# A change to a kernel

A Trainium2 kernel in Tile. Each change is traced through the code before it is run; then its result is given, and at the end why.

## The inputs

From the reference program:

~~~python
D_MODEL = 1024
BATCH = 1
SEQ = 2048
DEPTH = 1
PLE_DIM = 256
MIX_WIDTH = D_MODEL
NORM_EPS = 1e-6
D_FF = 4 * D_MODEL
GLA_WIDTH = MIX_WIDTH // 2
GLA_HEADS = 4
GLA_DV = GLA_WIDTH // GLA_HEADS
GLA_DK = GLA_DV // 2
GLA_KEY_WIDTH = GLA_HEADS * GLA_DK
GLA_GATE_RANK = 16
GLA_GATE_NORMALIZER = 16.0
GLA_CONV = 4
GLA_CHUNK = 64
GLA_COLS = 2 * GLA_KEY_WIDTH + 2 * GLA_WIDTH + GLA_GATE_RANK
GLA_SPLITS = (GLA_KEY_WIDTH, 2 * GLA_KEY_WIDTH, 2 * GLA_KEY_WIDTH + GLA_WIDTH, 2 * GLA_KEY_WIDTH + 2 * GLA_WIDTH)
RWKV_WIDTH = MIX_WIDTH - GLA_WIDTH
RWKV_HEAD = 64
RWKV_HEADS = RWKV_WIDTH // RWKV_HEAD
RWKV_DECAY_RANK = 32
RWKV_AAA_RANK = 32
RWKV_GATE_RANK = 96
RWKV_GN_EPS = 64e-5
RWKV_COLS = 3 * RWKV_WIDTH + RWKV_DECAY_RANK + RWKV_AAA_RANK + RWKV_GATE_RANK
RWKV_SPLITS = (RWKV_WIDTH, 2 * RWKV_WIDTH, 3 * RWKV_WIDTH, 3 * RWKV_WIDTH + RWKV_DECAY_RANK, 3 * RWKV_WIDTH + RWKV_DECAY_RANK + RWKV_AAA_RANK)
D_IN = GLA_COLS + RWKV_COLS
~~~

The reference program's inputs, by name, type and shape:

~~~text
x: float32 [1, 2048, 1024]
p: float32 [1, 1, 2048, 256]
ln_mix: float32 [1, 1024]
w_in: float32 [1, 1024, 3248]
gla_conv_w: float32 [1, 4, 1024]
gla_gk_w: float32 [1, 16, 256]
gla_gk_b: float32 [1, 256]
gla_norm_g: float32 [1, 128]
rwkv_mu: float32 [1, 1696]
rwkv_w0: float32 [1, 512]
rwkv_w2: float32 [1, 32, 512]
rwkv_a0: float32 [1, 512]
rwkv_a2: float32 [1, 32, 512]
rwkv_g2: float32 [1, 96, 512]
rwkv_k_k: float32 [1, 512]
rwkv_k_a: float32 [1, 512]
rwkv_r_k: float32 [1, 8, 64]
rwkv_gn_w: float32 [1, 512]
rwkv_gn_b: float32 [1, 512]
w_out: float32 [1, 1024, 1024]
ln_mlp: float32 [1, 1024]
w_ff1: float32 [1, 1024, 4096]
w_ff2: float32 [1, 4096, 1024]
ln_ple: float32 [1, 1024]
w_ple_gate: float32 [1, 1024, 1024]
w_ple_proj: float32 [1, 256, 1024]
ln_final: float32 [1024]
~~~

## The kernel

This version passes the check below. Parts that the changes do not touch are left out, as marked.

~~~python
from contextlib import ExitStack
import concourse.bass as bass
import concourse.tile as tile
from concourse import mybir
from concourse._compat import with_exitstack
from concourse.masks import make_identity
F32 = mybir.dt.float32
F32R = mybir.dt.float32r
I32 = mybir.dt.int32
U32 = mybir.dt.uint32
AF = mybir.ActivationFunctionType
ALU = mybir.AluOpType
AX = mybir.AxisListType
PSUM = bass.MemoryType.PSUM
P = 128
S = 2048
D = 1024
KT = 8
TB = 512
NB = S // TB
FF = 4096
FG = 8
AHEAD = 1
FETCH = 4
QF = 14
QS = 0.7
ZF = 5
ZS = 0.5
MF = 10
MS = 1
TAIL = 2
R_STEPS = 26
G_STEPS = 9
EPS = 1e-6
GN_EPS = 64e-5
DECAY = 0.6065306597126334
RSQRT_MAGIC = 0x5F3759DF
VEC_COLS = {}
# ... lines 39 to 46 left out
NV = _n
GLA_Q, GLA_K, GLA_V, GLA_G = 0, 2, 4, 8
RW_R, RW_K, RW_V = 12, 16, 20
NZ = 24
@with_exitstack
def tile_hybrid_block(ctx: ExitStack, tc: tile.TileContext, a: dict, out: bass.AP):
    nc = tc.nc
    V, A, G, T = nc.vector, nc.scalar, nc.gpsimd, nc.tensor
    const = ctx.enter_context(tc.tile_pool(name="const", bufs=1))
    sb = ctx.enter_context(tc.tile_pool(name="sb", bufs=1))
    ps = ctx.enter_context(tc.tile_pool(name="ps", bufs=1, space=PSUM))
    counter = [0]
    stage = ["c"]
    def st(shape, tag, bufs, dtype=F32):
        counter[0] += 1
        return sb.tile(shape, dtype, tag=tag, bufs=bufs, name=f"{stage[0]}.{tag}_{counter[0]}")
    def pt(tag, bufs, n=512):
        counter[0] += 1
        t = ps.tile([P, 512], F32, tag=tag, bufs=bufs, name=f"{stage[0]}.{tag}_{counter[0]}")
        return t[:, :n] if n < 512 else t
    def g2(n=TB):
        return st([P, 520], "g2", 10)[:, :n]
    def ht(n=TB, dtype=F32):
        return st([P, 520], "h", 8, dtype)[:, :n]
    def cx(n=TB, dtype=F32):
        return st([P, 520], "x", 32, dtype)[:, :n]
    def gx(n=512):
        return pt("gx", 4, n)
    def ct(shape, name, dtype=F32):
        return const.tile(shape, dtype, tag=name, name=name)
    def ld(dst, src):
        nc.sync.dma_start(dst, src)
    vec = ct([P, NV], "vec")
    ld(vec, a["vec"])
    def vc(name, i=0):
        lo, _ = VEC_COLS[name]
        return vec[:, lo + i : lo + i + 1]
    def vr(name):
        lo, hi = VEC_COLS[name]
        return vec[:, lo:hi]
    ident = ct([P, P], "ident")
    make_identity(nc, ident)
# ... lines 89 to 105 left out
    for half in range(2):
        for q in range(4):
            m = mask[64 * half : 64 * half + 64, 64 * q : 64 * q + 64]
            G.affine_select(
                out=m, in_=m, pattern=[[1, 64]], base=0 if q in (0, 3) else -1,
                channel_multiplier=-1, compare_op=ALU.is_ge, fill=0.0,
            )
    LEVELS = (16, 8, 4, 2, 1)
    lmask = {}
    def level_mask(s):
        def f():
            m = g2(64)
            G.memset(m, 1.0)
            G.affine_select(
                out=m, in_=m, pattern=[[-2 * s, 64 // s], [0, s]], base=0,
                channel_multiplier=1, compare_op=ALU.is_ge, fill=0.0,
            )
            G.affine_select(
                out=m, in_=m, pattern=[[2 * s, 64 // s], [0, s]], base=s - 1,
                channel_multiplier=-1, compare_op=ALU.is_ge, fill=0.0,
            )
            lmask[s] = ct([P, 64], f"lm{s}", U32)
            V.tensor_copy(lmask[s], m)
        return f
    convh = ct([P, 32], "convh")
    V.tensor_scalar(convh, vr("conv"), 0.5, None, ALU.mult)
    omu = ct([P, 14], "omu")
    V.tensor_scalar(omu, vr("mu"), -1.0, 1.0, ALU.mult, ALU.add)
    w0h = ct([P, 4], "w0h")
    V.tensor_scalar(w0h, vr("w0"), 0.5, None, ALU.mult)
    a0h = ct([P, 4], "a0h")
    V.tensor_scalar(a0h, vr("a0"), 0.5, None, ALU.mult)
    kah = ct([P, 4], "kah")
    V.tensor_scalar(kah, vr("k_a"), 0.5, None, ALU.mult)
    ka1 = ct([P, 4], "ka1")
    V.tensor_scalar(ka1, vr("k_a"), -0.5, 1.0, ALU.mult, ALU.add)
    ngh = ct([P, 1], "ngh")
    V.tensor_scalar(ngh, vr("norm_g"), 0.5, None, ALU.mult)
    w2s = cx(TB, F32R)[:96]
    a2s = cx(TB, F32R)[:96]
    gks = cx(256, F32R)[:96]
    g2h = cx(TB, F32R)[:96]
    g2l = cx(TB, F32R)[:96]
    def low_rank():
        for dst, key in ((w2s, "rwkv_w2"), (a2s, "rwkv_a2")):
            raw = g2()[:96]
            for q in range(3):
                ld(raw[32 * q : 32 * q + 32], a[key])
            V.tensor_copy(dst, raw)
            V.tensor_tensor(out=dst[64:96], in0=raw[64:96], in1=dst[64:96], op=ALU.subtract)
        raw = g2()[:96]
        G.memset(raw, 0.0)
        for q in range(3):
            ld(raw[32 * q : 32 * q + 16, :256], a["gla_gk_w"])
        V.tensor_copy(gks, raw[:, :256])
        V.tensor_tensor(out=gks[64:96], in0=raw[64:96, :256], in1=gks[64:96], op=ALU.subtract)
        raw = g2()[:96]
        ld(raw, a["rwkv_g2"])
        V.tensor_copy(g2h, raw)
        V.tensor_tensor(out=g2l, in0=raw, in1=g2h, op=ALU.subtract)
    gst = ct([P, 4, P], "gst")
    G.memset(gst, 0.0)
    qzero = [ct([P, 2, 2, 64], f"qz{x}") for x in range(2)]
    for t in qzero:
        G.memset(t, 0.0)
    rst = ct([P, 4, 64], "rst")
    G.memset(rst, 0.0)
    def dram(name, shape):
        return [tc.dram_tile(shape, F32, name=f"{name}{b}") for b in range(NB)]
    d_ar, d_bk = dram("d_ar", [P, 4, 2 * TB]), dram("d_bk", [P, 4, 2 * TB])
    d_v, d_bv, d_g = (dram(n, [P, 4, TB]) for n in ("d_v", "d_bv", "d_g"))
    d_gq, d_gk, d_gb = (dram(n, [P, 2, TB]) for n in ("d_gq", "d_gk", "d_gb"))
    d_gv, d_gg = (dram(n, [P, 4, TB]) for n in ("d_gv", "d_gg"))
    d_o = dram("d_o", [P, KT, TB])
    def rsqrt(v, n, tag):
        half = st([P, n], tag + "i", 1, I32)
        V.tensor_scalar(half, v.bitcast(I32), 1, None, ALU.logical_shift_right)
        yi = st([P, n], tag + "y", 2, I32)
        V.tensor_scalar(yi, half, -1, RSQRT_MAGIC, ALU.mult, ALU.add)
        y = yi.bitcast(F32)
        t = st([P, n], tag + "t", 1)
        for _ in range(3):
            V.tensor_tensor(out=t, in0=y, in1=y, op=ALU.mult)
            V.scalar_tensor_tensor(t, t, -0.5, v, ALU.mult, ALU.mult)
            V.scalar_tensor_tensor(y, t, 1.5, y, ALU.add, ALU.mult)
        return y
    wcount = [0]
    loaded = []
    def take_w():
        return loaded.pop(0)
    def load_w(src):
        raw = st([P, 1024], "wr", 3)
        ld(raw, src)
        parts = []
        for x in range(2):
            r = raw[:, 512 * x : 512 * x + 512]
            hi, lo = st([P, 512], "wh", 5, F32R), st([P, 512], "wl", 5, F32R)
            A.copy(hi, r)
            eng = G if wcount[0] % 2 and stage[0][0] == "z" else V
            wcount[0] += 1
            eng.tensor_tensor(out=lo, in0=r, in1=hi, op=ALU.subtract)
            parts.append((hi, lo))
        return parts
    def xt():
        return cx(TB, F32R)
    def split_x(x, gain=None, hi=None):
        hi, lo = hi or xt(), xt()
        if gain is None:
            A.copy(hi, x)
            V.tensor_tensor(out=lo, in0=x, in1=hi, op=ALU.subtract)
        else:
            A.activation(hi, x, AF.Copy, scale=gain)
            V.scalar_tensor_tensor(lo, x, gain, hi, ALU.mult, ALU.subtract)
        return hi, lo
    def mm3(acc, w, i, xs, start, stop, m=P):
        off = (i % 4) * P
        wh, wl = (t[:, off : off + m] for t in w[i // 4])
        T.matmul(acc, wh, xs[0], start=start, stop=False)
        T.matmul(acc, wh, xs[1], start=False, stop=False)
        T.matmul(acc, wl, xs[0], start=False, stop=stop)
    def thin(acc, w, x):
        for m in (0, 64):
            T.matmul(acc[m : m + 64], w[:, m : m + 64], x, start=True, stop=True)
    def panel(w, xs, m=P):
        acc = pt("mm", 4)
        for k in range(KT):
            mm3(acc[:m], w, k, xs[k], k == 0, k == KT - 1, m)
            if k == KT // 2 - 1:
                tick()
        return acc
    class Norm:
        def __init__(self):
            self.acc = None
            self.n = 0
        def add(self, h):
            if self.acc is None:
                self.acc = st([P, TB], "nacc", 2)
                A.activation(self.acc, h, AF.Square)
            else:
                sq = g2()
                A.activation(sq, h, AF.Square)
                V.tensor_tensor(out=self.acc, in0=self.acc, in1=sq, op=ALU.add)
            self.n += 1
        def rstd(self):
            self.sums()
            return self.spread()
        def sums(self):
            c = gx(4)
            for t in range(4):
                thin(c[:, t : t + 1], self.acc[:, t * P : t * P + P], ones1)
            v = st([P, 4], "nv", 2)
            V.tensor_scalar(v, c, 1.0 / D, EPS, ALU.mult, ALU.add)
            self.y = rsqrt(v, 4, "nr")
        def spread(self):
            y = self.y
            b = gx()
            for t in range(4):
                T.transpose(b[:, t * P : t * P + P], y[:, t : t + 1].to_broadcast([P, P]), ident)
            bs = st([P, TB], "nb", 2)
            A.copy(bs, b)
            return bs
    lastc = {}
    early = {}
    pcs = {}
    def z_units(b):
        units = []
        z = {}
        def fetch(k):
            while z["got"] < min(k + FETCH, KT if b == 0 else 2 * KT):
                x = g2()
                ld(x, a["xT"][b, :, z["got"] % KT, :])
                z["x"].append(x)
                z["got"] += 1
            return z["x"][k]
        def square(k):
            return lambda: z["n"].add(fetch(k))
        def rstd():
            z["n"].sums()
            pcs[b] = st([P, 4, 8], "pc", 4)
        def spread():
            z["bs"] = z["n"].spread()
        def operand(k):
            def f():
                if b == 0:
                    z["xs"].append(split_x(fetch(k), vc("ln_mix", k), hi()))
                else:
                    x = fetch(KT + k)
                    V.scalar_tensor_tensor(x, x, vc("ln_mix", k), z["bs"], ALU.mult, ALU.mult)
                    z["xs"].append(split_x(x, hi=hi()))
            return f
        z.update(n=Norm(), xs=[], x=[], got=0)
        hi = lambda: ht(TB, F32R) if b % 2 == 0 else None
        squares, operands = [square(k) for k in range(KT)], [operand(k) for k in range(KT)]
        early[b] = named(f"z{b}", operands) if b == 0 else (
            named(f"z{b}", squares + [rstd]), named(f"z{b}", [spread] + operands))
        def project(m=P):
            return panel(take_w(), z["xs"], m)
        def scaled(out, acc, m=P):
            if b == 0:
                V.tensor_tensor(out=out, in0=acc[:m], in1=z["bs"][:m], op=ALU.mult)
            else:
                A.copy(out, acc[:m])
        def normed(acc, m=P):
            if b > 0:
                return acc
            y = g2()
            scaled(y[:m], acc, m)
            return y
        def shift(y, m, mi):
            t = g2()
            A.activation(t[:m], y[:m], AF.Copy, scale=omu[:m, mi : mi + 1])
            mu = vc("mu", mi)[:m]
            V.scalar_tensor_tensor(t[:m, 1:], y[:m, 0 : TB - 1], mu, t[:m, 1:], ALU.mult, ALU.add)
            prev = lastc.get(("r", mi))
            if prev is not None:
                V.scalar_tensor_tensor(t[:m, 0:1], prev[:m], mu, t[:m, 0:1], ALU.mult, ALU.add)
            last = st([P, 1], f"lr{mi}", 2)
            A.copy(last[:m], y[:m, TB - 1 : TB])
            lastc[("r", mi)] = last
            return t
        def low_a():
# ... lines 327 to 331 left out
            def post():
# ... lines 333 to 362 left out
                for i in range(2):
                    V.tensor_tensor(out=xx[i], in0=xx[i], in1=ab[i], op=ALU.subtract)
                    for c in range(TB // P):
                        cs = slice(c * P, c * P + P)
                        V.tensor_tensor_scan(ab[i][:, cs], ones, xx[i][:, cs], 0.0, ALU.mult, ALU.add)
                    nc.sync.dma_start(d_gb[b][:, i], ab[i])
            return post
        def low_b():
            acc = project(96)
            def post():
# ... lines 373 to 378 left out
                for p in range(4):
# ... lines 380 to 385 left out
                    A.copy(g, pg)
                    nc.sync.dma_start(d_g[b][:, p], g)
            return post
        c8 = lambda t: t.rearrange("p (c t) -> p c t", t=64)
        m4 = lambda t: t.rearrange("p (m c t) -> p m c t", c=2, t=64)
        def rw_k(p):
            def f():
                k = shift(normed(project()), P, RW_K - RW_R + p)
                cols = slice(p * P, p * P + P)
                kq = g2()
                A.activation(kq, k, AF.Square, scale=vc("k_k", p))
                def post():
                    sp = gx(8)
                    for t in range(4):
                        thin(sp[:, 2 * t : 2 * t + 2], kq[:, t * P : t * P + P], bo2)
                    v = st([P, 8], "rnv", 1)
                    V.tensor_scalar(v, sp, 1e-24, None, ALU.max)
                    iv = rsqrt(v, 8, "rr")
                    ib = g2()
                    V.tensor_copy(ib.rearrange("p (t e) -> p t e", e=64), iv.unsqueeze(2).to_broadcast([P, 8, 64]))
                    pa = gx()
                    T.matmul(pa, a2s[:, cols], z["as"], start=True, stop=True)
                    an = g2()
                    A.activation(an, pa, AF.Tanh, bias=a0h[:, p : p + 1], scale=0.5)
                    kf = g2()
                    A.activation(kf, an, AF.Identity, bias=ka1[:, p : p + 1], scale=kah[:, p : p + 1])
                    A.activation(an, an, AF.Copy, bias=-0.5, scale=-0.5)
                    V.tensor_tensor(out=kf, in0=kf, in1=k, op=ALU.mult)
                    yield
                    ivb = gx()
                    for t in range(4):
                        T.transpose(ivb[:, t * P : t * P + P], ib[:, t * P : t * P + P], ident)
                    kkn = g2()
                    V.scalar_tensor_tensor(kkn, k, vc("k_k", p), ivb, ALU.mult, ALU.mult)
                    V.tensor_tensor(out=an, in0=an, in1=kkn, op=ALU.mult)
                    z["kkn"], z["an"], z["kf"] = kkn, an, kf
                return post
            return f
        def rw_r(p):
            def f():
                r = shift(normed(project()), P, p)
                cols = slice(p * P, p * P + P)
                def post():
                    pw = gx()
                    T.matmul(pw, w2s[:, cols], z["ws"], start=True, stop=True)
                    cs = g2()
                    A.activation(cs, pw, AF.Tanh, bias=w0h[:, p : p + 1], scale=0.5)
                    A.activation(cs, cs, AF.Copy, bias=0.5, scale=0.5)
                    V.tensor_tensor_scan(cs, rst64, cs, 0.0, ALU.mult, ALU.add)
                    ep = cx(520).rearrange("p (c t) -> p c t", t=65)
                    G.memset(ep[:, :, 0:1], 1.0)
                    A.activation(ep[:, :, 1:65], c8(cs), AF.Exp, scale=-DECAY)
                    A.activation(cs, cs, AF.Exp, scale=DECAY)
                    G.tensor_copy(pcs[b][:, p, :], ep[:, :, 64])
                    e4 = ep.rearrange("p (m c) t -> p m c t", c=2)
                    for x in range(2):
                        ms, cc = slice(2 * x, 2 * x + 2), slice(4 * x, 4 * x + 4)
                        ds_ = slice(TB * x, TB * x + TB)
                        ar, bk = g2(), g2()
                        av = ar.rearrange("p (m n) -> p m n", m=2)
                        V.tensor_tensor(
                            out=av[:, :, 64:192].rearrange("p m (c t) -> p m c t", c=2),
                            in0=m4(z["kkn"])[:, ms], in1=e4[:, ms, :, 0:64], op=ALU.mult)
                        V.tensor_tensor(
                            out=av.rearrange("p m (q t) -> p m q t", q=4)[:, :, 0:4:3, :],
                            in0=m4(r)[:, ms], in1=e4[:, ms, :, 1:65], op=ALU.mult)
                        nc.sync.dma_start(d_ar[b][:, p, ds_], ar)
                        bv = bk.rearrange("p (c n) -> p c n", n=P)
                        V.tensor_tensor(out=bv[:, :, 0:64], in0=c8(z["an"])[:, cc], in1=c8(cs)[:, cc], op=ALU.mult)
                        V.tensor_tensor(out=bv[:, :, 64:128], in0=c8(z["kf"])[:, cc], in1=c8(cs)[:, cc], op=ALU.mult)
                        nc.sync.dma_start(d_bk[b][:, p, ds_], bk)
                    V.scalar_tensor_tensor(r, r, vc("r_k", p), z["kf"], ALU.mult, ALU.mult)
                    z["rk"] = r
                return post
            return f
        def rw_v(p):
            def f():
                v = shift(normed(project()), P, RW_V - RW_R + p)
                def post():
                    nc.sync.dma_start(d_v[b][:, p], v)
                    pb = gx()
                    T.matmul(pb, bones, z["rk"], start=True, stop=True)
                    bv = g2()
                    V.tensor_tensor(out=bv, in0=v, in1=pb, op=ALU.mult)
                    nc.sync.dma_start(d_bv[b][:, p], bv)
                return post
            return f
        def conv(i):
            def f():
                acc = project()
                x = cx(TB + 3)
                prev = lastc.get(("c", i))
                if prev is None:
                    G.memset(x[:, 0:3], 0.0)
                else:
                    G.tensor_copy(x[:, 0:3], prev)
                scaled(x[:, 3:], acc)
                last = st([P, 3], f"lc{i}", 2)
                G.tensor_copy(last, x[:, TB : TB + 3])
                lastc[("c", i)] = last
                o = g2()
                A.activation(o, x[:, 3:], AF.Copy, scale=convh[:, 4 * i + 3 : 4 * i + 4])
                for j in range(3):
                    V.scalar_tensor_tensor(o, x[:, j : j + TB], convh[:, 4 * i + j : 4 * i + j + 1], o, ALU.mult, ALU.add)
                th = g2()
                A.activation(th, o, AF.Tanh)
                V.scalar_tensor_tensor(th, th, 1.0, o, ALU.add, ALU.mult)
                dst = d_gq[b][:, i] if i < GLA_K else d_gk[b][:, i - GLA_K] if i < GLA_V else d_gv[b][:, i - GLA_V]
                nc.sync.dma_start(dst, th)
            return f
        def gate(i):
            def f():
                y, th = normed(project()), g2()
                A.activation(th, y, AF.Tanh, scale=0.5)
                V.scalar_tensor_tensor(th, th, 1.0, y, ALU.add, ALU.mult)
                nc.sync.dma_start(d_gg[b][:, i - GLA_G], th)
            return f
        wz = a["w_z"]
        units += [(low_a, wz[NZ]), (low_b, wz[NZ + 1])]
        for p in range(4):
            units += [(rw_k(p), wz[RW_K + p]), (rw_r(p), wz[RW_R + p]), (rw_v(p), wz[RW_V + p])]
        units += [(conv(i), wz[i]) for i in range(GLA_G)]
        units += [(gate(i), wz[i]) for i in range(GLA_G, RW_R)]
        return named(f"z{b}", units)
    def gla_units(b, j):
        js = slice(j * P, j * P + P)
        u = []
        s_ = {}
        def load():
            q, k, bb = (st([P, 2, P], n, 1) for n in ("gq", "gk", "gb"))
            ld(q, d_gq[b][:, :, js])
            ld(k, d_gk[b][:, :, js])
            ld(bb, d_gb[b][:, :, js])
            v = st([P, 4, P], "gv", 1)
            ld(v, d_gv[b][:, :, js])
            s_.update(q=q, k=k, b=bb)
            dp = gx(4)
            qk = st([P, 2, P], "gqk", 3)
            V.tensor_tensor(out=qk, in0=q, in1=k, op=ALU.mult)
            for i in range(2):
                thin(dp[:, 2 * i : 2 * i + 2], qk[:, i], bo2)
            ds = st([P, 4], "gds", 1)
            V.tensor_copy(ds, dp)
            S_ = st([P, 4, P], "gS", 1)
            V.tensor_tensor(
                out=S_, in0=ident.unsqueeze(1).to_broadcast([P, 4, P]),
                in1=ds.unsqueeze(2).to_broadcast([P, 4, P]), op=ALU.mult,
            )
            s_["S"] = S_
            bank = gx()
            for h in range(4):
                T.transpose(bank[:, h * P : h * P + P], v[:, h], ident)
            vt = st([P, 4, P], "gvt", 1)
            A.copy(vt.rearrange("p h e -> p (h e)"), bank)
            s_["vt"] = vt
        u.append(load)
        def level(levels):
            def f():
                bank = gx(256 * len(levels))
                for x, s in enumerate(levels):
                    k, q = decayed(s, fine=True)
                    for i in range(2):
                        c0 = x * 256 + i * P
                        T.matmul(bank[:, c0 : c0 + P], k[:, i], q[:, i].rearrange("p e t -> p (e t)"), start=True, stop=True)
                for x, s in enumerate(levels):
                    n = P // (2 * s)
                    V.copy_predicated(
                        s_["S"].rearrange("p g (n h s) -> p g n h s", h=2, s=s)[:, :, :, 1, :],
                        lmask[s].rearrange("p (n s) -> p n s", s=s).unsqueeze(1).to_broadcast([P, 4, n, s]),
                        bank[:, x * 256 : x * 256 + 256].rearrange("p (g n s) -> p g n s", g=4, s=s),
                    )
            return f
        def decayed(s, fine=False):
            n = P // (2 * s)
            lv = lambda t: t.rearrange("p i (n h s) -> p i n h s", h=2, s=s)
            bb, kv, qv = lv(s_["b"]), lv(s_["k"]), lv(s_["q"])
            ref = bb[:, :, :, 0, s - 1 : s].to_broadcast([P, 2, n, s])
            e = st([P, 2, P], "ge", 2)
            ev = lv(e)
            V.tensor_tensor(out=ev[:, :, :, 0], in0=ref, in1=bb[:, :, :, 0], op=ALU.subtract)
            V.tensor_tensor(out=ev[:, :, :, 1], in0=bb[:, :, :, 1], in1=ref, op=ALU.subtract)
            A.activation(e, e, AF.Exp, scale=1.0 / 16.0)
            qk = st([P, 2, P], "gqk", 3)
            if fine:
                V.tensor_tensor(out=qk, in0=s_["k"], in1=e, op=ALU.mult)
                qz = qzero[LEVELS.index(s) % 2]
                for e_ in range(2):
                    er = slice(64 * e_, 64 * e_ + 64)
                    V.tensor_tensor(
                        out=qz[er, :, e_].rearrange("p i (n s) -> p i n s", s=s), in0=qv[er, :, :, 1], in1=ev[er, :, :, 1],
                        op=ALU.mult)
                return qk, qz
            V.tensor_tensor(out=lv(qk)[:, :, :, 0], in0=kv[:, :, :, 0], in1=ev[:, :, :, 0], op=ALU.mult)
            V.tensor_tensor(out=lv(qk)[:, :, :, 1], in0=qv[:, :, :, 1], in1=ev[:, :, :, 1], op=ALU.mult)
            return qk
        def coarse():
            banks = (gx(256), gx(256))
            S_ = s_["S"].rearrange("p (i e) t -> p e i t", e=2)
            for x, s in enumerate((64, 32)):
                qk = decayed(s)
                for h in range(4):
                    i, e_ = divmod(h, 2)
                    qc = qk[64 * e_ : 64 * e_ + 64, i]
# ... lines 589 to 593 left out
                for e_ in range(2):
                    for j0 in range(0, P, 2 * s):
                        A.copy(
                            S_[j0 : j0 + s, e_, :, j0 + s : j0 + 2 * s],
                            banks[e_][j0 : j0 + s, x * P : x * P + 2 * s].rearrange("p (i t) -> p i t", i=2))
        u.append(coarse)
        for s in range(0, len(LEVELS), 2):
            u.append(level(LEVELS[s : s + 2]))
        def chunk():
            bb, vt = s_["b"], s_["vt"]
# ... lines 604 to 638 left out
            s_["o"] = o
        u.append(chunk)
        def finish():
            o = s_["o"]
# ... lines 643 to 654 left out
            sg = st([P, 4, P], "gvt", 1)
            ld(sg, d_gg[b][:, :, js])
            V.scalar_tensor_tensor(
                sg.rearrange("p h e -> p (h e)"), bank, ngh, sg.rearrange("p h e -> p (h e)"), ALU.mult, ALU.mult)
            nc.sync.dma_start(d_o[b][:, 0:4, js], sg)
        u.append(finish)
        return u
    NJ = S // P
    dlt = [tc.dram_tile([32, 32, 32], F32, name=f"dlt{x}") for x in range(NJ)]
    dtt = [tc.dram_tile([32, 32, 32], F32, name=f"dtt{x}") for x in range(NJ)]
    dtp = [tc.dram_tile([16, 32, 32], F32, name=f"dtp{x}") for x in range(NJ)]
    TT = ct([P, 8, 64], "TT")
    G.memset(TT, 0.0)
    lo, hi = slice(0, 64), slice(64, 128)
    halves = (lo, hi)
    def rwkv_units(b, j):
        js = slice(j * P, j * P + P)
# ... lines 672 to 674 left out
        def load():
            js2 = slice(j * 256, j * 256 + 256)
            we, wo, bk = (st([P, 4, 2, P], n, 1) for n in ("rwe", "rwo", "rbk"))
            f3 = lambda t: t.rearrange("z p c n -> z p (c n)")
            ld(f3(bk)[lo], d_bk[b][lo, :, js2])
            for x in range(2):
                for p in range(4):
                    ld(bk[hi, p, :, 64 * x : 64 * x + 64],
                       d_bk[b][hi, p, js2].rearrange("z (c n) -> z c n", n=P)[:, :, 64 - 64 * x : 128 - 64 * x])
            ld(f3(we)[lo], d_ar[b][lo, :, js2])
            ld(f3(wo)[hi], d_ar[b][hi, :, js2])
            v = st([P, 4, P], "rv", 1)
            ld(v, d_v[b][:, :, js])
            s_.update(we=we, wo=wo, bk=bk, v=v)
            s_["gb"] = st([P, 4, 2, P], "rgb", 1)
            s_["pe"] = st([P, 2, 4, 64], "rpe", 1)
            s_["po"] = st([P, 2, 4, 64], "rpo", 1)
        u.append(load)
        def gram(pp):
            def f():
# ... lines 695 to 712 left out
        def solve():
            gbv = s_["gb"].rearrange("z p c n -> z p (c n)")
            dl = dlt[job].rearrange("(k e p c) s t -> k e s p c t", k=2, e=2, p=4)
            for e in range(2):
                for k in range(2):
                    rows = slice(64 * e + 32 * k, 64 * e + 32 * k + 32)
                    for c in range(2):
                        co = 64 + 64 * c + 32 * k
                        nc.sync.dma_start(dl[k, e, :, :, c, :], gbv[rows, :, co : co + 32])
            lt = st([P, 32, 32], "rlt", 1)
            for r in range(4):
                ld(lt[32 * r : 32 * r + 32], dlt[job])
            s_["lt"] = lt
        def trans():
# ... lines 727 to 740 left out
            for c in range(2):
                A.copy(s_["pe"][hi, c], tv[halves[c], 0])
                V.tensor_copy(s_["po"][lo, c], tv[halves[c], 1])
        def rows(t0, t1):
            def f():
# ... lines 746 to 755 left out
                for t in range(t0, t1):
                    n, k = t // 4 + 1, slice(0 if t < 16 else 16, t + 1)
                    pr = st([P, 8, 32], "rpr", 1)
                    V.tensor_tensor(
# ... lines 760 to 771 left out
        def place():
# ... lines 773 to 775 left out
            for r in range(4):
                nc.sync.dma_start(dtt[job][:, r : r + 29 : 4, :], tt[32 * r : 32 * r + 32])
                nc.sync.dma_start(dtp[job][:, :, 8 * r : 8 * r + 8], tp[32 * r : 32 * r + 16])
            T11 = st([P, 4, 2, 32], "rT11", 1)
            dv = dtt[job].rearrange("(k e p q) s t -> k q e s p t", k=2, e=2, p=4)
            TTv = TT.rearrange("z (p e) t -> z e p t", e=2)
            for q in range(2):
                for k in range(2):
                    r0 = 64 * (1 - q) + 32 * k
                    for e in range(2):
                        ld(TTv[r0 : r0 + 32, e, :, 32 * k : 32 * k + 32], dv[k, q, e])
            dp = dtp[job].rearrange("(e p c) s t -> e s p c t", e=2, p=4)
            for e in range(2):
                ld(T11[64 * e : 64 * e + 32].rearrange("z p c t -> z (p c) t"), dp[e].rearrange("s p c t -> s (p c) t"))
            s_["T11"] = T11
        def join():
            T11 = s_["T11"]
            gbv = s_["gb"].rearrange("z p c n -> z p (c n)")
            w1s = st([P, 8, 32], "rwt", 1)
            for e in range(2):
                w1 = gx(P)
                ar = slice(64 * e, 64 * e + 32)
                for p in range(4):
                    for q in range(2):
                        r1 = 64 * (1 - q) + 32
                        co = 64 + 64 * q + 32
                        T.matmul(w1[r1 : r1 + 32, p * 32 : p * 32 + 32], gbv[ar, p, co : co + 32], T11[ar, p, q], start=True, stop=True)
                for r1 in (32, 96):
                    A.copy(
                        w1s[r1 : r1 + 32].rearrange("z (p e) (i r) -> z e p i r", e=2, r=4)[:, e],
                        w1[r1 : r1 + 32].rearrange("z (p r i) -> z p i r", p=4, r=4))
            yield
            w2 = gx(256)
            for h in range(8):
                for q in range(2):
                    r0 = 64 * (1 - q)
                    r1 = r0 + 32
                    hs = slice(h * 32, h * 32 + 32)
                    T.matmul(w2[r0 : r0 + 32, hs], w1s[r1 : r1 + 32, h], TT[r1 : r1 + 32, h, 32:64], start=True, stop=True)
            for q in range(2):
                r0 = 64 * (1 - q)
                A.copy(TT[r0 : r0 + 32, :, 32:64], w2[r0 : r0 + 32].rearrange("z (h t) -> z h t", h=8))
        hv = lambda t: t.rearrange("z (p e n) -> z e p n", e=2, n=64)
        def chain(c):
            def f():
# ... lines 821 to 824 left out
                if c == 0:
                    A.copy(P2[0][lo, 0], rst[lo])
                    A.copy(P2[1][hi, 0], rst[hi])
                    s_["y"] = st([P, 512], "ry", 1)
                xy = pt("gx", 4)
# ... lines 830 to 837 left out
                uv = ub.rearrange("z (p e) -> z p e", p=4)
                A.copy(P2[0][lo, c], uv[lo])
                V.tensor_copy(P2[1][hi, c], uv[hi])
                yield
                db = gx(256)
# ... lines 843 to 847 left out
                if c == 0:
                    V.tensor_tensor(out=P2[0][lo, 1], in0=wt[lo], in1=pcb[lo], op=ALU.mult)
                    V.tensor_tensor(out=P2[1][hi, 1], in0=wt[hi], in1=pcb[hi], op=ALU.mult)
                V.tensor_tensor(out=rst, in0=wt, in1=pcb, op=ALU.mult)
                y2 = gx(256)
                for h, p, e in heads:
                    er = halves[e]
                    T.matmul(y2[er, p * 64 : p * 64 + 64], s_["gb"][er, p, c, 64 * c : 64 * c + 64], P2[e][er, c, p], start=True, stop=True)
                for e in range(2):
                    V.tensor_tensor(
                        out=hv(s_["y"][yr])[:, e], in0=hv(xs[yr])[:, e],
                        in1=y2[halves[e]].rearrange("z (p n) -> z p n", n=64), op=ALU.add)
            return f
        def norm():
            y = s_["y"]
            y3 = y.rearrange("z (h e) -> z h e", h=8)
            mu = st([P, 8], "rmu", 1)
            V.tensor_reduce(mu, y3, AX.X, ALU.add)
            V.tensor_scalar(mu, mu, 1.0 / 64.0, None, ALU.mult)
            V.tensor_tensor(out=y3, in0=y3, in1=mu.unsqueeze(2).to_broadcast([P, 8, 64]), op=ALU.subtract)
            sq = st([P, 512], "rv", 1)
            A.activation(sq, y, AF.Square)
            v = st([P, 8], "rvv", 1)
            V.tensor_reduce(v, sq.rearrange("z (h e) -> z h e", h=8), AX.X, ALU.add)
            V.tensor_scalar(v, v, 1.0 / 64.0, GN_EPS, ALU.mult, ALU.add)
            rs = rsqrt(v, 8, "rn")
            V.tensor_tensor(out=y3, in0=y3, in1=rs.unsqueeze(2).to_broadcast([P, 8, 64]), op=ALU.mult)
            yield
            bank = gx()
            for p in range(4):
                T.transpose(bank[:, p * P : p * P + P], y[:, p * P : p * P + P], ident)
            bg = st([P, 2, 4, P], "rlt", 1)
            bv, g = bg[:, 0], bg[:, 1]
            ld(bv, d_bv[b][:, :, js])
            ld(g, d_g[b][:, :, js])
            o = st([P, 4, P], "rxs", 1)
            for p in range(4):
                A.activation(o[:, p], bank[:, p * P : p * P + P], AF.Identity, bias=vc("gn_b", p), scale=vc("gn_w", p))
            V.tensor_tensor(out=o, in0=o, in1=bv, op=ALU.add)
            V.tensor_tensor(out=o, in0=o, in1=g, op=ALU.mult)
            nc.sync.dma_start(d_o[b][:, 4:8, js], o)
        u += [gram(0), gram(1), solve, trans]
        u += [rows(1, 6), rows(6, 10), rows(10, 13), rows(13, 16), rows(16, 20), rows(20, 25), rows(25, 32)]
        u += [place, idle, join, chain(0), chain(1), norm]
        return u
    def idle():
        pass
    def chain_jobs(units, letter, b):
        for j in range(TB // P):
            for f in units(b, j):
                stage[0] = f"{letter}{b}{j}"
                g = f()
                if g is not None:
                    for _ in g:
                        yield
                        stage[0] = f"{letter}{b}{j}"
                yield
    def mix(b):
        return [
            (chain_jobs(rwkv_units, "r", b), R_STEPS * (TB // P)),
            (chain_jobs(gla_units, "g", b), G_STEPS * (TB // P)),
        ]
    H = {}
    def out_units(b):
        u = []
        s_ = {}
        def prep():
            xs = []
            for k in range(KT):
                o = g2()
                ld(o, d_o[b][:, k])
                xs.append(split_x(o))
            s_["xs"] = xs
            H[b] = {"h": [], "n": Norm(), "xs": []}
        u.append(prep)
        def f_(n):
            def f():
                x = g2()
                ld(x, a["xT"][b, :, n, :])
                acc = panel(take_w(), s_["xs"])
                h = ht()
                V.tensor_tensor(out=h, in0=x, in1=acc, op=ALU.add)
                H[b]["h"].append(h)
                H[b]["n"].add(h)
                H[b]["xs"].append(split_x(h, vc("ln_mlp", n)))
            return f
        for n in range(KT):
            u.append((f_(n), a["w_o"][n]))
        return named(f"o{b}", u)
    def ffn_units(b):
        u = []
        s_ = {}
        def prep():
            s_["xs"] = H[b]["xs"]
            H[b]["xs"] = []
        u.append(prep)
        def up(g, i):
            def f():
                acc = panel(take_w(), s_["xs"])
                first = g == 0 and i == 0
                if first:
                    H[b]["n"].sums()
                def post():
                    if first:
                        s_["bs"] = H[b]["n"].spread()
                        H[b]["n"] = Norm()
                    r = g2()
                    V.tensor_tensor(out=r, in0=acc, in1=s_["bs"], op=ALU.mult)
                    V.scalar_tensor_tensor(r, r, 0.0, r, ALU.max, ALU.mult)
                    s_.setdefault(g, [None] * FG)[i] = split_x(r)
                if g == 0 and i < 2:
                    return post
                post()
            return f
        def down(g, n):
            def f():
                acc = panel(take_w(), s_[g])
                h = H[b]["h"][n]
                V.tensor_tensor(out=h, in0=h, in1=acc, op=ALU.add)
                if g == FF // P // FG - 1:
                    H[b]["n"].add(h)
                    H[b]["xs"].append(split_x(h, vc("ln_ple", n)))
            return f
        for g in range(FF // P // FG):
            for i in range(FG):
                u.append((up(g, i), a["w_1"][g * FG + i]))
            for n in range(KT):
                u.append((down(g, n), a["w_2"][g, n]))
        return named(f"f{b}", u)
    def ple_units(b):
        u = []
        s_ = {}
        def prep():
            s_["xs"] = H[b]["xs"]
            s_["p"] = []
            for k in range(2):
                x = g2()
                ld(x, a["pT"][b, :, k, :])
                s_["p"].append(split_x(x))
        u.append(prep)
        def gated(n, acc):
            pr = pt("mm", 4)
            for k in range(2):
                mm3(pr, s_["wp"], (n % 4) * 2 + k, s_["p"][k], k == 0, k == 1)
            th = g2()
            V.tensor_tensor(out=th, in0=acc, in1=s_["bs"], op=ALU.mult)
            A.activation(th, th, AF.Tanh, scale=0.5)
            V.scalar_tensor_tensor(th, th, 1.0, pr, ALU.add, ALU.mult)
            h = H[b]["h"][n]
            V.scalar_tensor_tensor(h, th, 0.5, h, ALU.mult, ALU.add)
            H[b]["n"].add(h)
        def first():
            accs = [panel(take_w(), s_["xs"])]
            H[b]["n"].sums()
            accs.append(panel(take_w(), s_["xs"]))
            s_["bs"] = H[b]["n"].spread()
            H[b]["n"] = Norm()
            s_["wp"] = take_w()
            for n in range(2):
                gated(n, accs[n])
        def f_(n):
            def f():
                if n % 4 == 0:
                    s_["wp"] = take_w()
                gated(n, panel(take_w(), s_["xs"]))
            return f
        wg, wp = a["w_g"], a["w_p"]
        u.append((first, wg[0], wg[1], wp[0]))
        for n in range(2, KT):
            u.append((f_(n), *((wp[n // 4],) if n % 4 == 0 else ()), wg[n]))
        def fin():
            bs = H[b]["n"].rstd()
            for k in range(KT):
                h = H[b]["h"][k]
                V.scalar_tensor_tensor(h, h, vc("ln_final", k), bs, ALU.mult, ALU.mult)
                nc.sync.dma_start(out[b, :, k, :], h)
        done[b] = named(f"p{b}", [fin])
        return named(f"p{b}", u)
    done = {}
    def block(b):
        o = out_units(b)
        return o[:2] + done.get(b - 1, []) + o[2:] + ffn_units(b) + ple_units(b)
    flow = {"slot": 0, "slots": 1, "side": []}
    def tick():
        flow["slot"] += 1
        name = stage[0]
        for x in flow["side"]:
            while x[2] < x[1] and x[2] * (flow["slots"] - TAIL) < flow["slot"] * x[1]:
                next(x[0], None)
                x[2] += 1
        stage[0] = name
    def steps(post):
        g = post()
        if g is not None:
            yield from g
    def run(segments):
        srcs = [w for m, _ in segments for u in m for w in u[2]]
        got = taken = 0
        late = []
        for m, side in segments:
            flow.update(slot=0, slots=2 * sum(len(u[2]) > 0 for u in m), side=[[g, n, 0] for g, n in side])
            for name, f, w in m:
                taken += len(w)
                stage[0] = name
                while got < min(len(srcs), taken + AHEAD):
                    loaded.append(load_w(srcs[got]))
                    got += 1
                post = f()
                for x in list(late):
                    stage[0], g = x
                    if next(g, late) is late:
                        late.remove(x)
                if post is not None:
                    late.append((name, steps(post)))
                if w:
                    tick()
            for x in flow["side"]:
                for _ in x[0]:
                    pass
    def named(name, units):
        units = [u if isinstance(u, tuple) else (u,) for u in units]
        return [(name, u[0], u[1:]) for u in units]
    z = [z_units(b) for b in range(NB)]
    def weave(units, first, step, extra):
        extra, at, got = list(extra), first, []
        for i, u in enumerate(units):
            got.append(u)
            while extra and i >= at:
                got.append(extra.pop(0))
                at += step
        return got + extra
    def ahead(units, b):
        n = len(units)
        return weave(weave(units, n - ZF, ZS, early[b][1]), n - QF, QS, early[b][0])
    masks = named("c", [level_mask(s) for s in LEVELS])
    run([
        (early[0] + z[0][:1] + named("c", [low_rank]) + weave(ahead(z[0][1:], 1), MF, MS, masks), []),
        (ahead(z[1], 2) + ahead(z[2], 3) + z[3], mix(0)),
        (block(0), mix(1)),
        (block(1), mix(2)),
        (block(2), mix(3)),
        (block(3) + done[3], []),
    ])
def pack(inputs):
    import numpy as np
    i = {k: np.asarray(v) for k, v in inputs.items()}
    w_in = i["w_in"][0]
    g, r = w_in[:, :1536], w_in[:, 1552:]
    low_a = np.concatenate(
        [r[:, 1536:1600], w_in[:, 1536:1552], np.zeros((D, 48), w_in.dtype)], axis=1)
    low_b = np.concatenate([r[:, 1600:1696], np.zeros((D, 32), w_in.dtype)], axis=1)
    wz = np.concatenate([g, r[:, :1536], low_a, low_b], axis=1)
    def panels(w):
        k, n = w.shape
        return np.ascontiguousarray(
            w.reshape(k // P, P, n // P, P).transpose(2, 1, 0, 3).reshape(n // P, P, k))
    def cols(v):
        return v.reshape(-1, P).T
    mu = i["rwkv_mu"][0]
    pad = lambda v: np.concatenate([v, np.zeros(P - v.shape[0], v.dtype)])
    conv = i["gla_conv_w"][0].reshape(4, 8, P).transpose(2, 1, 0).reshape(P, 32)
    vec = np.concatenate([
# ... lines 1110 to 1114 left out
    ], axis=1)
    w2 = i["w_ff2"][0].reshape(FF // P // FG, FG, P, KT, P).transpose(0, 3, 2, 1, 4)
    wp = i["w_ple_proj"][0].reshape(2, P, 2, 4, P).transpose(2, 1, 3, 0, 4)
    c = np.ascontiguousarray
    return {
        "xT": c(i["x"][0].reshape(NB, TB, KT, P).transpose(0, 3, 2, 1)),
        "pT": c(i["p"][0, 0].reshape(NB, TB, 2, P).transpose(0, 3, 2, 1)),
        "w_z": panels(wz),
        "w_o": panels(i["w_out"][0]),
        "w_1": panels(i["w_ff1"][0]),
        "w_2": c(w2.reshape(FF // P // FG, KT, P, 1024)),
        "w_g": panels(i["w_ple_gate"][0]),
        "w_p": c(wp.reshape(2, P, 1024)),
        "vec": c(vec),
        "gla_gk_w": c(i["gla_gk_w"][0]),
# ... lines 1130 to 1133 left out
def kernel(**inputs):
# ... lines 1135 to 1139 left out
    aps = {
        k: nc.dram_tensor(k, v.shape, mybir.dt.from_np(v.dtype), kind="ExternalInput").ap()
        for k, v in arrays.items()
    }
    out = nc.dram_tensor("outT", (NB, P, KT, TB), F32, kind="ExternalOutput").ap()
# ... lines 1145 to 1150 left out
~~~

## The check

Each version is built for the chip and then run in the instruction-level simulator with its race detector on. The run must end, and the outputs must be finite and agree with the reference within bounds. A version can fail by a data race, a semaphore race, a deadlock, NaN or inf, wrong values, a read of memory that it has not written, or a refusal by the build. The simulator fills memory that was never written with NaN and refuses most reads of bytes that still belong to an earlier tile. Tile gives a tile its slot at its first write; tiles of one tag take their slots in the order in which the code first writes them, while other ready work may be reordered; a deadlock over slots is found when the kernel is built.

## Change 1, to the kernel above

~~~diff
--- before.py
+++ after.py
@@ -191,21 +191,44 @@
         return y
     wcount = [0]
     loaded = []
+    wcache = {}
+    pending = []
     def take_w():
         return loaded.pop(0)
+    def w_tile(dtype):
+        return st([P, 1024], "w", 8, dtype)
+    def store_w():
+        while pending:
+            dst, t = pending.pop(0)
+            nc.sync.dma_start(dst, t.bitcast(F32))
     def load_w(src):
-        raw = st([P, 1024], "wr", 3)
+        key, src = src
+        parts = []
+        if key in wcache:
+            for x in range(2):
+                t = w_tile(F32R)
+                ld(t.bitcast(F32), wcache[key][x])
+                parts.append((t[:, :512], t[:, 512:]))
+            return parts
+        raw = w_tile(F32)
         ld(raw, src)
-        parts = []
+        store_w()
+        wcache[key] = []
         for x in range(2):
             r = raw[:, 512 * x : 512 * x + 512]
-            hi, lo = st([P, 512], "wh", 5, F32R), st([P, 512], "wl", 5, F32R)
+            t = w_tile(F32R)
+            hi, lo = t[:, :512], t[:, 512:]
             A.copy(hi, r)
             eng = G if wcount[0] % 2 and stage[0][0] == "z" else V
             wcount[0] += 1
             eng.tensor_tensor(out=lo, in0=r, in1=hi, op=ALU.subtract)
             parts.append((hi, lo))
+            d = tc.dram_tile([P, 1024], F32, name=f"wc_{key[0]}_{'_'.join(map(str, key[1:]))}_{x}")
+            wcache[key].append(d)
+            pending.append((d, t))
         return parts
+    def wsrc(name, *at):
+        return (name, *at), a[name][at if len(at) > 1 else at[0]]
     def xt():
         return cx(TB, F32R)
     def split_x(x, gain=None, hi=None):
@@ -500,7 +523,7 @@
                 V.scalar_tensor_tensor(th, th, 1.0, y, ALU.add, ALU.mult)
                 nc.sync.dma_start(d_gg[b][:, i - GLA_G], th)
             return f
-        wz = a["w_z"]
+        wz = [wsrc("w_z", i) for i in range(NZ + 2)]
         units += [(low_a, wz[NZ]), (low_b, wz[NZ + 1])]
         for p in range(4):
             units += [(rw_k(p), wz[RW_K + p]), (rw_r(p), wz[RW_R + p]), (rw_v(p), wz[RW_V + p])]
@@ -932,7 +955,7 @@
                 H[b]["xs"].append(split_x(h, vc("ln_mlp", n)))
             return f
         for n in range(KT):
-            u.append((f_(n), a["w_o"][n]))
+            u.append((f_(n), wsrc("w_o", n)))
         return named(f"o{b}", u)
     def ffn_units(b):
         u = []
@@ -970,9 +993,9 @@
             return f
         for g in range(FF // P // FG):
             for i in range(FG):
-                u.append((up(g, i), a["w_1"][g * FG + i]))
+                u.append((up(g, i), wsrc("w_1", g * FG + i)))
             for n in range(KT):
-                u.append((down(g, n), a["w_2"][g, n]))
+                u.append((down(g, n), wsrc("w_2", g, n)))
         return named(f"f{b}", u)
     def ple_units(b):
         u = []
@@ -1011,7 +1034,7 @@
                     s_["wp"] = take_w()
                 gated(n, panel(take_w(), s_["xs"]))
             return f
-        wg, wp = a["w_g"], a["w_p"]
+        wg, wp = [wsrc("w_g", n) for n in range(KT)], [wsrc("w_p", n) for n in range(2)]
         u.append((first, wg[0], wg[1], wp[0]))
         for n in range(2, KT):
             u.append((f_(n), *((wp[n // 4],) if n % 4 == 0 else ()), wg[n]))
~~~

### Trace

1. The hunks in order.
- Hunk 1a: adds `wcache`, `pending`, `w_tile` (tag "w", 8 slots of [P, 1024]) and `store_w`, which writes queued tiles to DRAM.
- Hunk 1b: `load_w` now takes a (key, AP) pair. A known key loads two F32R tiles from DRAM tiles. A new key loads the raw panel, calls `store_w()`, splits the panel into two [P, 1024] tiles (hi, lo), creates two DRAM tiles and queues two stores. Tags "wr", "wh" and "wl" go away.
- Hunk 1c: adds `wsrc`, which returns a key tuple and a slice.
- Hunks 2 to 5: `wz`, `w_o`, `w_1`, `w_2`, `wg` and `wp` are passed through `wsrc`.

2. SBUF space. Before: "wr" 3 x 4096 = 12288 bytes, "wh" 5 x 2048 = 10240 and "wl" 10240, in total 32768 bytes per partition. After: 8 x 4096 = 32768. There is no growth, so space closes.

3. Python plumbing. Does `srcs = [w for m, _ in segments for u in m for w in u[2]]` still hold one entry per panel? `named` makes `u[1:]`, and each element is now a pair `(key, ap)`, so one entry remains one panel. `key, src = src` unpacks it. `wsrc("w_2", g, n)` indexes with the tuple `(g, n)`, and the others use `at[0]`. In `first`, three pairs follow the function, so `take_w` is matched three times. `mm3` uses `for t in w[i // 4]` on pairs of [P, 512] views, and a slice of a view gives [P, m]. The two indices i // 4 = 0 and 1 match the two parts. This closes.

4. Operands of the miss path. `A.copy(hi, r)` and the subtract write halves of one tile: columns 0 to 511 and 512 to 1023, disjoint. ScalarE, VectorE and GpSimd may all write SBUF. The store `nc.sync.dma_start(dst, t.bitcast(F32))` has F32 on both sides. This matters because the Trainium skill (DMA: Bandwidth & Descriptors) ties a dtype cast to the GpSimd queue and says a float32r destination always casts. The load is `ld(t.bitcast(F32), ...)`, F32 to F32, so no cast on the sync queue. Whether the builder accepts F32R matmul operands whose bytes came from an F32 DMA is something the Trainium skill does not say, and no line printed decides it.

5. Slots of "w". Can loading wait for ever? A miss needs raw plus two tiles, 3 of 8. In a middle trip with AHEAD = 1, the current panel holds 2 and the next needs 3, total 5, plus 2 if the previous panel's store is unfinished, total 7. For `first` with `(wg[0], wg[1], wp[0])`, wg0 is already loaded; wg1, wp0 and wg2 follow. Six tiles plus raw plus the first tile of wg2 make 8, and the second would be a ninth. It waits until wg0's panel and store release a slot. The matmuls of wg0 need no tile of wg2, and wg0's store is issued in wg1's load, so that wait ends. While wp0 is held to n = 3: wp0 2, wg3 2, wp1 3, total 7. No cycle among these.

6. Who writes the cache before its first read? `wcache[key]` is filled at the miss with handles `d`, but the bytes are written only by `store_w`:
`dst, t = pending.pop(0)` / `nc.sync.dma_start(dst, t.bitcast(F32))`.
`store_w()` is called at one place, after `ld(raw, src)` on the miss path. The hit branch returns before it: `return parts` inside `if key in wcache`. So the stores of one missed panel are issued only when the next panel misses.

7. First trips. Load 1 is ("w_z", 24): a miss, `pending` empty, two stores queued. Load 2 is ("w_z", 25): a miss, `store_w` issues the stores of 24, then 25's two are queued. Load 3 is ("w_z", 16): the stores of 25 are issued. Each panel is stored one miss late. For 24 that store precedes its reuse by 24 further loads, so early keys are sound.

8. Last trip of block 0. `z_units` orders low_a (24), low_b (25), for each p 16+p, 12+p, 20+p, then conv 0 to 7, then `gate(i)` for i in `range(GLA_G, RW_R)`, that is 8 to 11. `weave` and `ahead` insert units without weights and keep the order. So the 26th miss is ("w_z", 11); its load issues the stores of ("w_z", 10) and queues ("w_z", 11) parts 0 and 1. After it `pending` has two entries.

9. Which load is next? With AHEAD = 1, the unit of gate(11) in z0 has `taken = 26` and loads source 27, the first of z[1]: ("w_z", 24), a hit. Segment 2 is `ahead(z[1], 2) + ahead(z[2], 3) + z[3]`, 78 panels, every key already in `wcache`. None calls `store_w`. The next miss is ("w_o", 0), source 105, requested as the look-ahead of the last unit of z[3].

10. What happens at source 52? It is ("w_z", 11) for z[1]. `key in wcache` is true, so `ld(t.bitcast(F32), wcache[key][x])` reads DRAM tiles `wc_w_z_11_0` and `wc_w_z_11_1`. Could an earlier line have written them? The only writer is the pair still in `pending`. Could the scheduler move the store ahead of the read? Dependencies follow traced order: the read is traced at source 52, the store at source 105, so the store is a write after a read and is ordered behind it. The reads at sources 78 and 104 also precede the store. All three blocks read bytes nobody has written.

11. Consequence. The read meets never-written DRAM tiles, and Tile has not even seen a first write of them by then. If the read were let through, NaN fill would go into `gate(11)` of block 1, through `acc` and `d_gg[1]`, towards `d_o`. The unwritten read comes before any such output.

12. Remaining places. The two tiles of ("w_z", 11) keep 2 of 8 slots through segment 2; the remaining 6 cover two hit panels of 2 tiles each, so this adds no starvation. For the later weights: block(0) misses w_o, w_1, w_2, w_g, w_p; the last miss is wg[7], left in `pending`. Blocks 1, 2 and 3 then hit everything, and `store_w` is never called again. So ("w_g", 7) is read by block 1 with no store anywhere in the program. The same fault repeats, later.

13. Weighing. Space, shapes, dtypes and slots close by steps 2 to 5, with the F32R producer rule left open. The certain fault, on every schedule, is the read of `wc_w_z_11_*` before its store is traced, followed by ("w_g", 7), which is never stored. NaN downstream would be only the sequel, and a slot or allocation stall on the unwritten DRAM tile is a lesser possibility. The forecast is a read of never-written memory.

Verdict before the run: it reads memory that it has not written, or goes out of bounds (chance of passing: 3 in 100).

### Result

The version produced NaN or inf.

~~~text
NonfiniteError: wc_w_z_11_0_2001 has 131072 nan elements, 100%
~~~

## Trying a fix

Step 10 found this fault: `wc_w_z_11_0_2001`, 131072 NaN elements, is the [128, 1024] part 0 of ("w_z", 11), read by a hit before its store. A repair must flush `pending` before any cache read; the hit branch also covers ("w_g", 7) of step 12.

~~~diff
--- before.py
+++ after.py
@@ -206,4 +206,5 @@
         parts = []
         if key in wcache:
+            store_w()
             for x in range(2):
                 t = w_tile(F32R)
~~~

Source 27 now flushes ("w_z", 11) before its read at source 52, and the first load of block 1 flushes ("w_g", 7). Tile then sees write before read. No tile is added, and the two held tiles are released sooner. The remaining risks are a slot stall from the shifted order and a fault in the cached F32R bytes that the NaN hid; the build already passed with those loads, so both look small. Chance of passing: 89 in 100.

The patched version passed the check.

The pass confirms the order: both kinds of late store are now traced before their reads; the patched version was not run on a chip. It cures the fault. `pending` holds entries at two hits, source 27 and block 1's first load; at every other hit the added call does nothing. The try's "before any cache read" is stricter than needed: the flush must come before the read of a panel that is still in `pending`. Calling `store_w()` in `run` after the first segment and after the segment of `block(0)` would also do that, though source 27 is read before the first of these calls.

## Why change 1 failed

The deciding order is read from the code; the rule that goes with it is that Tile keeps dependencies in traced order, so a load gets only what stores traced before it wrote. The NaN fill comes from the checker. Before the change no weight passed through DRAM tiles: `load_w` read each panel from its input and split it anew, so no read of a weight depended on an earlier store.

On a chip (not run) the code alone settles harm: the load would fetch whatever DRAM held, so `gate(11)` of blocks 1 to 3 would use wrong weights.

The trace in hindsight. The cause was reached, in steps 8 to 10, and step 12 found the second panel. The counts 26, 52, 78, 104 and 105 recompute, as do 32768 bytes and 8 slots.

Step 13 and the verdict name the right place but the wrong kind of failure in "The forecast is a read of never-written memory": the check reported NaN on the cache tile itself, not a separate unwritten-read refusal. Its "slot or allocation stall on the unwritten DRAM tile" did not occur.

The doubt of steps 4 and 13 about F32R tiles filled through `t.bitcast(F32)` is settled for this check by the patched version, which keeps those lines. No deciding step rested on left-out lines.

To carry over. When a cache defers its stores to a later call, list every path that makes that call and check the last entry queued before a run of hits, and the last entry of the program.
